# A change to a kernel

A Trainium2 kernel in raw Bass. Each change is traced through the code before it is run; then its result is given, and at the end why.

## The inputs

From the reference program:

~~~python
D_MODEL = 1024
BATCH = 1
SEQ = 512
DEPTH = 1
PLE_DIM = 256
MLA_HEADS = 4
QK_NOPE_DIM = 128
QK_ROPE_DIM = 64
QK_HEAD_DIM = QK_NOPE_DIM + QK_ROPE_DIM
V_HEAD_DIM = 128
Q_LORA_RANK = 256
KV_LORA_RANK = 128
ROPE_THETA = 10000.0
MLA_WIDTH = MLA_HEADS * V_HEAD_DIM
Q_BLOCK = 128
MLSTM_HEADS = 4
MLSTM_HEAD_DIM = 128
MLSTM_WIDTH = MLSTM_HEADS * MLSTM_HEAD_DIM
CONV_WIDTH = 4
CHUNK = 64
D_MIX = MLA_WIDTH + MLSTM_WIDTH
IN_SIZES = (Q_LORA_RANK, KV_LORA_RANK, QK_ROPE_DIM, MLSTM_WIDTH, MLSTM_WIDTH, MLSTM_WIDTH, MLSTM_WIDTH, MLSTM_HEADS, MLSTM_HEADS)
D_IN = sum(IN_SIZES)
D_FF = ((8 * D_MODEL + 3 * 256 - 1) // (3 * 256)) * 256
EPS = 1e-6
DIFF_HEADS = 4
DIFF_HEAD_DIM = 64
DIFF_WIDTH = DIFF_HEADS * 2 * DIFF_HEAD_DIM
FOX_HEADS = 8
FOX_HEAD_DIM = 64
FOX_WIDTH = FOX_HEADS * FOX_HEAD_DIM
MIX_WIDTH = DIFF_WIDTH + FOX_WIDTH
IN_COLS = 3 * DIFF_WIDTH + 3 * FOX_WIDTH + FOX_HEADS
D_FF_2 = 4 * D_MODEL
N_BUCKETS = 32
MAX_DISTANCE = 128
NEG = -1e30
def setup_inputs(seed=0):
    out = dict(first_inputs(seed))
    for name, value in second_inputs(seed + 1).items():
        if name != "x":
            out[name + "_2"] = value
    return out
def setup_inputs(seed=0):
    import zlib
    import numpy as np
    out = dict(_drawn_inputs(seed))
    spreads = {}
    factors = {'q_norm': 4.841,
     'kv_norm': 2.756,
     'conv_b': 14.835,
     'gate_bias_i': 200.0,
     'b_f_2': 48.032,
     'lam_q1_2': 200.0,
     'lam_k1_2': 4.229,
     'lam_q2_2': 120.336,
     'lam_k2_2': 21.592,
     'subln_g_2': 2.743,
     'mlstm_norm': 5.226}
    for name, (base, spread) in spreads.items():
        noise = np.random.default_rng([zlib.crc32(name.encode()), seed]).standard_normal(out[name].shape)
        drawn = base * np.exp(spread * noise) if base else spread * noise
        out[name] = __import__('jax').numpy.asarray(drawn.astype(out[name].dtype))
    for name, factor in factors.items():
        out[name] = (out[name] * factor).astype(out[name].dtype)
    return out
~~~

## The kernel

This version passes the check below. Parts that the changes do not touch are left out, as marked.

~~~python
import math
from contextlib import ExitStack
import numpy as np
import concourse.bass as bass
from concourse import mybir
F32 = mybir.dt.float32
F32R = mybir.dt.float32r
I32 = mybir.dt.int32
ALU = mybir.AluOpType
ACT = mybir.ActivationFunctionType
AXIS_X = mybir.AxisListType.X
P = 128
S = 512
ST = S // P
D = 1024
KD = D // P
EPS = 1e-6
NEG = -1e30
Q_RANK, KV_RANK, ROPE, NOPE, MLA_V, MLA_H = 256, 128, 64, 128, 128, 4
ML_H, ML_D, ML_W, TAPS = 4, 128, 512, 4
# ... lines 21 to 25 left out
C_MK, C_MV, C_MO, C_MI = (C_MQ + n * ML_W for n in (1, 2, 3, 4))
# ... lines 27 to 30 left out
DF_H, DF_D, FX_H, FX_D = 4, 64, 8, 64
W2 = 512
# ... lines 33 to 35 left out
DF_SCALE = DF_D ** -0.5
FX_SCALE = FX_D ** -0.5
BUCKETS, MAX_DISTANCE = 32, 128
BIAS_W = 3 * P
DOWN = 2.0 ** -32
CLAMP = 2.0 ** 58
OVERFLOWS = 2.0 ** 28.5
SLAB = 8
PHASES = [("mv", 4), ("gates1", 1), ("mq", 4), ("mk", 4), ("mo0", 1), ("mo1", 1), ("mo2", 1), ("mo3", 1),
# ... lines 45 to 52 stand in the diff
for _name, _n in PHASES:
    SLAB0[_name] = NSLABS
    NSLABS += _n
COLS, NCOLS = {}, 0
for _name, _n in [("attn_pre_norm", 8), ("attn_post_norm", 8), ("ffn_pre_norm", 8), ("ffn_post_norm", 8),
# ... lines 58 to 61 left out
    COLS[_name] = NCOLS
# ... lines 63 to 74 stand in the diff
SPLITS = ([f"mv{t}" for t in range(ST)] + [f"mq{h}" for h in range(4)] + [f"mk{h}" for h in range(4)] + ["r"]
          + ["cq0", "cq1", "ckv", "kpe0", "kpe1", "qpe0", "qpe1"] + [f"v{t}" for t in range(ST)]
# ... lines 77 to 80 left out
SPLIT_NO = {name: n for n, name in enumerate(SPLITS)}
# ... lines 82 to 91 stand in the diff
_s = _e = _u = _h = 0
for _name in ATTN:
# ... lines 94 to 97 left out
    _h += HEADS[_name]
# ... lines 99 to 105 stand in the diff
A_QPE_H, A_QPE_L, A_KH, A_KL, A_KPE_H, A_KPE_L, A_VH, A_VL = (SET + n for n in (8, 10, 12, 16, 20, 21, 22, 26))
ARENA = SET + 30
PROB, MO, TMP, SSUM, SQ, RSTD, NTILES = 0, 4, 8, 10, 11, 13, 14
RANK_SQ = (PROB + 3, SQ + 1, MO + 2)
POS, TURNS = MO, MO + 1
SIN, COS = POS, TURNS
PT_BANKS, STAT_BANK = (3, 4), 7
# ... lines 113 to 116 left out
def at_head(a, step, lag):
    h = (step - lag) // ST
    return h if step >= lag and (step - lag) % ST == 0 and h < HEADS[a] - (a == "ml") else None
def first_turn(it):
    return isinstance(it, int) and it == 0
def plan_psum(sem):
    uses, freed = {}, {}
    def use(key, bank, full, free, turns=1, step=0):
        uses[key] = (bank, freed.get(bank), full)
        freed[bank] = (free[0], free[1] + (turns - 1) * step)
    def slab(name, n=0):
        return (sem.slab_used, SLAB0[name] + n + 1)
    def split(name):
        return (sem.operand_lo, SPLIT_NO[name] + 1)
    def stat(name, used, value, bank_of=STAT_BANK):
        n = NORM_NO[name]
# ... lines 133 to 139 stand in the diff
            use(key, STAT_BANK, slab(key), (sem.gate_in, int(key[2]) + 1))
        else:
            use(key, STAT_BANK, slab(key), (sem.projected, PROJECTED.index(key) + 1))
    def attention(a, tail=None):
        per, _ = PER_UNIT[a]
        for step in range(HEADS[a] * ST + LAG_TAIL[a]):
# ... lines 146 to 153 stand in the diff
                if a == "ml" and j == 1:
# ... lines 155 to 162 left out
                free = {"ml": (sem.sq_done, SQ0.get(f"ml{u // ST}", 0) + 1), "df": (sem.ctx_scaled, u // ST + 1)}
# ... lines 164 to 174 left out
    use("bias", STAT_BANK, (sem.bias_ready, 1), (sem.bias_row, 1))
# ... lines 176 to 178 left out
    use("kpe", 3, slab("kpe"), (sem.rope_read, 1))
    stat("cq", sem.rank_scaled, 2)
    stat("ckv", sem.rank_scaled, 3, 4)
# ... lines 182 to 197 left out
        use(("first", "glu", i), i, (sem.slab_used, SLAB0["glu"] + GROUP), glu_free(i))
# ... lines 199 to 205 left out
    for m in range(KD):
        use(("ple", m), (3, 4, 5, 6, 0, 1, 3, 4)[m], (sem.slab_used, SLAB0["ple"] + max(GROUP, m + 1)), (sem.ple_sigmoid, m + 1))
    for t in range(ST):
        use(f"dv{t}", t, slab("dv", 3), split(f"dv{t}"))
# ... lines 210 to 222 stand in the diff
        if half == 0:
            for i in range(GROUP):
                use(("first", "up", i), (0, 1, 4, 5)[i], (sem.slab_used, SLAB0["up_0"] + GROUP), (sem.relu_done, i + 1))
# ... lines 226 to 234 left out
class Semaphores:
    def __init__(self, new):
        self.slab_hi = new("slab_hi")
        self.slab_lo = new("slab_lo")
        self.slab_used = new("slab_used")
# ... lines 240 to 246 left out
        self.sq_done = new("sq_done")
        self.ssum_done = new("ssum_done")
        self.stat_ready = new("stat_ready")
        self.root_done = new("root_done")
        self.rstd_done = new("rstd_done")
        self.spread_ready = new("spread_ready")
        self.rstd_copied = new("rstd_copied")
        self.u_hi = new("u_hi")
        self.u_lo = new("u_lo")
# ... lines 256 to 258 left out
        self.out_copied = new("out_copied")
# ... lines 260 to 270 left out
        self.operand_hi = new("operand_hi")
# ... lines 272 to 283 left out
        self.ctx_scaled = new("ctx_scaled")
        self.head_normed = new("head_normed")
        self.mix_hi = new("mix_hi")
        self.mix_lo = new("mix_lo")
# ... lines 288 to 306 left out
        self.projected = new("projected")
# ... lines 308 to 315 left out
        self.forget_row = new("forget_row")
# ... lines 317 to 322 left out
        self.half_added = new("half_added")
# ... lines 324 to 329 stand in the diff
    with ExitStack() as ctx:
# ... lines 331 to 338 stand in the diff
        w_hi, w_lo = sb("w_hi", [P, 2, SLAB * P], F32R), sb("w_lo", [P, 2, SLAB * P], F32R)
        square = sb("square", [P, 3, P], F32)
        square_r = sb("square_r", [P, 3, P], F32R)
        cols = sb("cols", [P, NCOLS], F32)
# ... lines 343 to 349 stand in the diff
        root_table = sb("root_table", [P, 1], F32)
        sub_gain = sb("sub_gain", [P, 1], F32)
        lam_inv = sb("lam_inv", [P, 1], F32)
        bank = [ctx.enter_context(nc.psum_tensor(f"bank{n}", [P, S], F32)) for n in range(8)]
        ident = square[:, 0]
        ident_r, mask_r, flip_r = (square_r[:, n] for n in range(3))
        def t(n):
            return tiles[:, n]
        def ar(n):
            return arena[:, n]
        def col(name, n=0):
            return cols[:, COLS[name] + n:COLS[name] + n + 1]
        sem = Semaphores(lambda name: ctx.enter_context(nc.semaphore(name)))
        uses = plan_psum(sem)
        slab_loaded = [ctx.enter_context(nc.semaphore(f"slab_loaded{n}")) for n in range(2)]
        x_loaded = [ctx.enter_context(nc.semaphore(f"x_loaded{k}")) for k in range(KD)]
        def full(eng, key, it=0, step=0):
            b, _, (filled, value) = uses[key]
            eng.wait_ge(filled, at(value, it, step))
            return bank[b]
# ... lines 370 to 457 left out
        def _(pe):
            def claim(key):
                b, before, _ = uses[key]
                if before:
                    pe.wait_ge(*before)
                return bank[b]
            def three(o, ws, xs, first, last):
                pe.matmul(o, ws[0], xs[0], start=first, stop=False)
                pe.matmul(o, ws[0], xs[1], start=False, stop=False)
                return pe.matmul(o, ws[1], xs[0], start=False, stop=last)
            def slab(n, slot, blk, width=P):
                return [w[:, slot, blk * P:blk * P + width] for w in (w_hi, w_lo)]
            def arrived(name, n=0, it=0, step=0):
                s = SLAB0[name] + n
                pe.wait_ge(sem.slab_lo, at(s + 1, it, step))
                return s % 2
            def u(k):
                return u_hi[:, k], u_lo[:, k]
            def pair(hi, lo, rows=slice(0, P), cols_=slice(0, S)):
                return arena[rows, hi, cols_], arena[rows, lo, cols_]
            def u_ready(r, k):
                pe.wait_ge(sem.u_lo, KD * r + k + 1)
            def features(key, slot, blk, xs):
                o = claim(key)
                for k, x in enumerate(xs):
                    last = three(o[:, :], slab(0, slot, blk + k), x, k == 0, k == len(xs) - 1)
                return last
# ... lines 485 to 509 left out
            def stat(name):
# ... lines 511 to 526 left out
                for i in range(ST):
                    for n, square_ in enumerate(squares):
                        last = pe.matmul(o[:, i:i + 1], square_[:, i * P:(i + 1) * P], col("one"), start=n == 0, stop=n == len(squares) - 1)
                last.then_inc(sem.stat_ready, 1)
            def spread(name):
                o = claim(("spread", name))
# ... lines 533 to 542 stand in the diff
                    v = step - LAG_PV
                    if 0 <= v < units and v % 2:
                        h, i = v // ST, v % ST
                        b, before, _ = uses[("ctx", a, h)]
# ... lines 547 to 572 left out
                    if 0 <= v < units:
# ... lines 574 to 577 left out
                        for j in range(i + 1):
                            last = pe.transpose(o[:, j * P:(j + 1) * P], tiles[:, src, j * P:(j + 1) * P], ident)
                        last.then_inc(sem.pT_ready, 1)
                    if tail and at_head(a, step, LAG_HEAD + 1) is not None:
                        stat(f"{a}{at_head(a, step, LAG_HEAD + 1)}")
# ... lines 583 to 589 stand in the diff
            tokens("mv", "mv", fresh=0, norm="attn_pre")
            features("gates1", arrived("gates1"), 0, [u(k) for k in range(KD)]).then_inc(sem.slab_used, 1)
# ... lines 592 to 606 left out
            pe.matmul(claim("bias")[0:DF_H, :], rel_bias, onehot, start=True, stop=True).then_inc(sem.bias_ready, 1)
# ... lines 608 to 630 left out
            pe.wait_ge(sem.operand_lo, SPLIT_NO["cq1"] + 1)
# ... lines 632 to 635 left out
            pe.wait_ge(sem.operand_lo, SPLIT_NO["ckv"] + 1)
# ... lines 637 to 639 left out
            for h in range(MLA_H):
                features(f"kn{h}", slot, h, [u(2)]).then_inc(sem.slab_used if h == MLA_H - 1 else sem.keys_ready, 1)
# ... lines 642 to 648 stand in the diff
                w = (i + 1) * P
# ... lines 650 to 725 left out
            def df_score(n, h, i):
# ... lines 727 to 732 left out
                for j in range(2):
# ... lines 734 to 736 left out
                    for part in range(2):
                        pe.matmul(o[:, w - near:w], flip_r, bias_tile(part, h)[:, BIAS_W - near:BIAS_W], start=False, stop=False)
# ... lines 739 to 747 stand in the diff
                if n == 0:
# ... lines 749 to 754 left out
                sel = arena[0:FX_H, SEL + h // 4, (h % 4) * P:(h % 4 + 1) * P]
# ... lines 756 to 763 stand in the diff
                def up(it, half=half, first_loop=first_loop):
                    for i in range(2):
                        slot = arrived(f"up_{half}", i, it, 2)
# ... lines 767 to 803 left out
        def _(act):
# ... lines 805 to 812 left out
            def operand_hi(name, dst, src, scale=1.0):
                nc.scalar.activation(dst, src, ACT.Copy, scale=scale).then_inc(sem.operand_hi, 1)
# ... lines 815 to 821 stand in the diff
                    if n:
                        act.wait_ge(sem.stat_ready, n)
                    dst = t(SSUM)
# ... lines 825 to 841 left out
            def rows_of_factors(name):
                nc.scalar.activation(t(RSTD), full(act, ("spread", name))[:, :], ACT.Copy).then_inc(sem.rstd_copied, 1)
            def tokens_hi(name, dst, norm=None):
# ... lines 845 to 851 stand in the diff
                slots = 4
                for step in range(units + LAG_TAIL[a]):
# ... lines 854 to 860 left out
                    if 0 <= v < units:
                        n = UNIT0[a] + v
                        w = (v % ST + 1) * P
                        o = full(act, ("pT", a, v))
# ... lines 865 to 874 stand in the diff
                    e = EXP0[a] + PER_UNIT[a][1] * n + j
# ... lines 876 to 895 left out
            nc.scalar.activation(l_row, e_row, ACT.Ln, bias=cols[0:ML_H, COLS["one"]:COLS["one"] + 1]).then_inc(sem.gate_log, 1)
# ... lines 897 to 922 left out
            nc.scalar.activation(bias_rows, full(act, "bias")[0:DF_H, :], ACT.Copy).then_inc(sem.bias_row, 1)
# ... lines 924 to 932 left out
                        act.wait_ge(sem.pT_ready, UNIT0["ml"] + ML_H * ST)
# ... lines 934 to 944 left out
                nc.scalar.activation(tiles[:, PROB + exp_slot("ml", n, 0), 0:w], o[:, 0:w], ACT.Exp,
                                     bias=neg_m[:, i * ML_H + h:i * ML_H + h + 1]).then_inc(sem.exp_done, 1)
# ... lines 947 to 956 left out
                        act.wait_ge(sem.head_normed, (0 if a == "ml" else ML_H) + h + 1)
# ... lines 958 to 962 left out
                    act.wait_ge(sem.mix_lo, HEAD0["ml"] + h - 1)
# ... lines 964 to 1071 left out
            def projected_hi(key):
                n, h = PROJECTED.index(key), int(key[2])
                scale = {"dq": DF_SCALE, "fq": FX_SCALE}.get(key[:2], 1.0)
                act.wait_ge(sem.projected, n + 1)
                operand_hi(key, ar((QH if key[1] == "q" else KH) + h), t(TMP), scale)
# ... lines 1077 to 1080 left out
            act.wait_ge(sem.bias_loaded, 16)
# ... lines 1082 to 1109 stand in the diff
            rows_of_factors("mlp_pre_2")
            for half in range(2):
                first = KF1 + half * HALF2
# ... lines 1113 to 1146 left out
        def _(dve):
            steps = [0]
            def link(ins):
                steps[0] += 1
                ins.then_inc(sem.dve_step, 1)
                dve.wait_ge(sem.dve_step, steps[0])
            def tt(o, a, b, op):
                return nc.vector.tensor_tensor(o, a, b, op)
            def stt(o, a, s, b, op0, op1, accum_out=None):
                return nc.vector.scalar_tensor_tensor(o, a, s, b, op0, op1, accum_out=accum_out)
# ... lines 1157 to 1160 left out
            def slab_lo(s, it=0, step=0):
                s += 1
                if isinstance(it, int) and at(s, it, step) >= NSLABS:
                    return
                dve.wait_ge(sem.slab_hi, at(s + 1, it, step))
                low(w_lo[:, s % 2], raw[:, s % 2], w_hi[:, s % 2]).then_inc(sem.slab_lo, 1)
            def operand_lo(name, dst, src, hi, scale=1.0):
                dve.wait_ge(sem.operand_hi, SPLIT_NO[name] + 1)
                low(dst, src, hi, scale).then_inc(sem.operand_lo, 1)
            def split_bank(name, hi, lo, scale=1.0):
# ... lines 1171 to 1177 stand in the diff
                    dve.wait_ge(sem.ssum_done, at(ADD0[name] + before, it, step))
                tt(t(SSUM), t(SSUM), t(SQ + k % 2), ALU.add).then_inc(sem.ssum_done, 1)
            def clear_sum(name):
# ... lines 1181 to 1193 stand in the diff
                dve.wait_ge(sem.u_hi, KD * r + k + 1)
# ... lines 1195 to 1204 left out
            posts = [0]
# ... lines 1206 to 1212 stand in the diff
                    if k >= 2:
# ... lines 1214 to 1230 left out
            def attention(a, normalise, maxima, head, taken, split=None):
                units = HEADS[a] * ST
                for step in range(units + LAG_TAIL[a]):
                    v = step - LAG_LO
                    if 0 <= v < units:
                        n = UNIT0[a] + v
                        w = (v % ST + 1) * P
                        dve.wait_ge(sem.pT_hi, n + 1)
# ... lines 1239 to 1252 stand in the diff
                def run(step):
# ... lines 1254 to 1270 left out
            def one_softmax(a):
                def run(v, e, w):
                    p = tiles[:, PROB + exp_slot(a, v, 0), 0:w]
                    return nc.vector.tensor_scalar(p, p, rowinv[:, e:e + 1], None, ALU.mult)
                return run
# ... lines 1276 to 1337 left out
                    dve.wait_ge(sem.pT_ready, UNIT0["ml"] + ML_H * ST - (key == "cq0"))
# ... lines 1339 to 1366 left out
                    dve.wait_ge(sem.pT_ready, UNIT0["ml"] + v - 1)
                p = tiles[:, PROB + prob_slot("ml", v), 0:w]
                stt(p, o[:, 0:w], 1.0, tiles[:, PROB + exp_slot("ml", v, 0), 0:w], ALU.mult, ALU.mult,
                    accum_out=rowsum[:, e:e + 1]).then_inc(sem.gated, 1)
# ... lines 1371 to 1376 left out
            def mix_low(a, h, r, tile, src):
                dve.wait_ge(sem.mix_hi, HEAD0[a] + h + 1)
                low(arena[r, MIX_LO + tile], src, arena[r, MIX_HI + tile]).then_inc(sem.mix_lo, 1)
# ... lines 1380 to 1466 left out
            def sum_squares(name, norm, slabs, it):
                last_turn = isinstance(it, int) and it == KD // 2 - 1
                for i in range(2):
                    for n in range(slabs):
                        slab_lo(SLAB0[name] + slabs * i + n, it, 2 * slabs)
                    if not (last_turn and i == 1):
                        add_square(norm, i, it, 2, before=1 + i)
# ... lines 1474 to 1535 left out
            def projected(key):
                n = PROJECTED.index(key)
                o = full(dve, key)
                if n:
                    dve.wait_ge(sem.operand_lo, SPLIT_NO[PROJECTED[n - 1]] + 1)
                tt(t(TMP), o[:, :], t(RSTD), ALU.mult).then_inc(sem.projected, 1)
            def projected_lo(key):
                n, h = PROJECTED.index(key), int(key[2])
                scale = {"dq": DF_SCALE, "fq": FX_SCALE}.get(key[:2], 1.0)
                hi, lo = (QH, QL) if key[1] == "q" else (KH, KL)
                operand_lo(key, ar(lo + h), t(TMP), ar(hi + h), scale)
# ... lines 1547 to 1557 left out
                p0, p1 = (tiles[:, PROB + exp_slot("df", v, j), 0:w] for j in range(2))
                link(tt(lam_inv[:, :], rowinv[:, e + 1:e + 2], lam[:, :], ALU.mult))
                link(nc.vector.tensor_scalar(p1, p1, lam_inv[:, 0:1], None, ALU.mult))
                return stt(p0, p0, rowinv[:, e:e + 1], p1, ALU.mult, ALU.subtract)
            def df_head(step):
# ... lines 1563 to 1590 stand in the diff
            stt(a, f, -1.0, f, ALU.mult, ALU.max).then_inc(sem.forget_abs, 1)
            dve.wait_ge(sem.forget_log, 1)
# ... lines 1593 to 1608 stand in the diff
            clear_sum("mlp_post_2")
# ... lines 1610 to 1659 left out
def blocks(w, rows, columns):
    return np.concatenate([w[r * P:(r + 1) * P, c] for r in rows for c in columns], axis=1)
def by_feature(w, columns):
    return [blocks(w, range(k, min(k + SLAB, len(w) // P)), [columns]) for k in range(0, len(w) // P, SLAB)]
def by_token(w, c):
    return [blocks(w, [2 * n, 2 * n + 1], [slice(c, c + S)]) for n in range(KD // 2)]
def by_group(w):
    return by_token(w, 0)
def each_tile(w, c, width):
    return [slab for n in range(c, c + width, P) for slab in by_feature(w, slice(n, n + P))]
def pack(i):
    w = i["w_in"]
    zeros = np.zeros((D, P), np.float32)
    gates1, gates2 = zeros.copy(), zeros.copy()
# ... lines 1674 to 1676 left out
    slabs = by_token(w, C_MV) + by_feature(gates1, slice(0, P))
# ... lines 1678 to 1686 left out
    slabs.append(np.concatenate(pairs, axis=1))
# ... lines 1688 to 1702 left out
    for h in range(4):
# ... lines 1704 to 1711 stand in the diff
            slabs += by_group(i["w_up_2"])
            first = GROUP * P
# ... lines 1714 to 1747 left out
def kernel(**inputs):
# ... lines 1749 to 1766 left out
    args = [nc.dram_tensor(f"in_{name}", a.shape, mybir.dt.from_np(a.dtype), kind="ExternalInput").ap() for name, a in arrays.items()]
    args.append(nc.dram_tensor("out_hT", (D, S), F32, kind="ExternalOutput").ap())
# ... lines 1769 to 1771 left out
~~~

## The check

Each version is built for the chip and then run in the instruction-level simulator with its race detector on. The run must end, and the outputs must be finite and agree with the reference within bounds. A version can fail by a data race, a semaphore race, a deadlock, NaN or inf, wrong values, a read of memory that it has not written, or a refusal by the build. The simulator fills memory that was never written with NaN and refuses most reads of bytes that still belong to an earlier tile.

## Change 1, to the kernel above

~~~diff
--- before.py
+++ after.py
@@ -45,8 +45,8 @@
           ("cq0", 1), ("cq1", 1), ("ckv", 1), ("kpe", 1), ("uqpe", 1), ("ukv", 1),
           ("uq", 1), ("out1", KD), ("glu", 2 * KF1), ("down1", 3 * KD), ("proj", 2), ("ple", KD),
           ("dv", 4), ("dq0", 1), ("dk0", 1), ("dq1", 1), ("dk1", 1), ("dq2", 1), ("dk2", 1), ("dq3", 1), ("dk3", 1),
-          ("fq0", 1), ("fk0", 1), ("fq1", 1), ("fk1", 1), ("gates2", 1), ("fv", 4),
-          ("fq2", 1), ("fk2", 1), ("fq3", 1), ("fk3", 1), ("out2", KD),
+          ("fq0", 1), ("fk0", 1), ("gates2", 1), ("fq1", 1), ("fk1", 1), ("fv", 4),
+          ("fq2", 1), ("fk2", 1), ("fq3", 1), ("fk3", 1), ("out2a", KD // 2), ("out2b", KD // 2),
           ("up_0", HALF2), ("down_0", 2 * KD), ("up_1", HALF2), ("down_1", 2 * KD)]
 GROUP = 4
 SLAB0, NSLABS = {}, 0
@@ -63,12 +63,13 @@
     NCOLS += _n
 NORMS = ([("attn_pre", KD, KD - 1)] + [(f"ml{h}", 1, 0) for h in range(ML_H - 1)] + [("cq", 2, 0), ("ckv", 1, 0), ("ml3", 1, 0)]
          + [("attn_post", KD, KD), ("ffn_pre", KD, KD - 1), ("ffn_post", KD, KD), ("pre_2", KD, KD - 1)]
-         + [(f"df{h}", 1, 0) for h in range(DF_H)]
+         + [("df", DF_H, 0)]
          + [("post_2", KD, KD), ("mlp_pre_2", KD, KD - 1), ("mlp_post_2", KD, KD)])
-NORM_NO, SQ0, ADD0 = {}, {}, {}
+NORM_NO, SQ0, ADD0, RSTD0 = {}, {}, {}, {}
 _sq = _add = 0
 for _n, (_name, _t, _a) in enumerate(NORMS):
     NORM_NO[_name], SQ0[_name], ADD0[_name] = _n, _sq, _add
+    RSTD0[_name] = _n + (DF_H - 1 if "df" in NORM_NO and _name != "df" else 0)
     _sq += _t
     _add += _a
 ADDS = {name: a for name, _, a in NORMS}
@@ -82,10 +83,22 @@
 ATTN = ["ml", "mla", "df", "fx"]
 HEADS = {"ml": ML_H, "mla": MLA_H, "df": DF_H, "fx": FX_H}
 PER_UNIT = {"ml": (2, 1), "mla": (1, 1), "df": (2, 2), "fx": (1, 1)}
-FILLS = {"ml": {0: "mo2", 1: "mo3", 17: "cq0", 18: "cq1", 19: "ckv", 20: "kpe"},
-         "mla": {0: "qn1", 2: "qn2", 4: "qn3"},
-         "df": {0: "dk1", 1: "dq2", 3: "dk2", 5: "dq3", 7: "dk3", 9: "fq0", 13: "fk0", 17: "fq1", 21: "fk1"},
-         "fx": {0: "fq2", 2: "fk2", 10: "fq3", 14: "fk3"}}
+def halves(key, *steps):
+    return {step: (key, n * KD // 2, (n + 1) * KD // 2) for n, step in enumerate(steps)}
+def eighth(m, step):
+    return {step: (f"oa{m}", 0, KD // 2)}
+FILLS = {"ml": {step: (key, 0, KD) for step, key in ((0, "mo2"), (1, "mo3"), (17, "cq0"), (18, "cq1"), (19, "ckv"), (20, "kpe"))},
+         "mla": {0: ("qn1", 0, 2), 2: ("qn2", 0, 2), 4: ("qn3", 0, 2)},
+         "df": (halves("dk1", 0, 1) | halves("dq2", 2, 3) | halves("dk2", 4, 5) | halves("dq3", 6, 7) | halves("dk3", 8, 9)
+                | halves("fq0", 10, 11) | halves("fk0", 12, 13) | halves("gates2", 14, 15) | halves("fq1", 16, 17) | halves("fk1", 18, 19)),
+         "fx": (halves("fq2", 1, 2) | halves("fk2", 4, 5) | halves("fq3", 7, 8) | halves("fk3", 10, 11)
+                | eighth(0, 13) | eighth(1, 16) | eighth(2, 18) | eighth(3, 21) | eighth(4, 24) | eighth(5, 27) | eighth(6, 30) | eighth(7, 33))}
+def fill_begun(a, step):
+    f = FILLS[a].get(step)
+    return f[0] if f and f[1] == 0 else None
+def fill_ended(a, step):
+    f = FILLS[a].get(step)
+    return f[0] if f and (f[2] == KD or f[0][:2] in ("qn", "oa")) else None
 DRAIN = [("ml", step) for step in FILLS["ml"] if step >= HEADS["ml"] * ST]
 PROJECTED = ["dq0", "dk0", "dq1", "dk1", "dq2", "dk2", "dq3", "dk3", "fq0", "fk0", "fq1", "fk1", "fq2", "fk2", "fq3", "fk3"]
 SCORE0, EXP0, UNIT0, HEAD0 = {}, {}, {}, {}
@@ -99,7 +112,8 @@
 NEXP = _e
 LAG_EXP, LAG_NORM, LAG_T, LAG_LO, LAG_PV = 1, 2, 3, 4, 5
 LAG_HEAD = LAG_PV + ST
-LAG_TAIL = {"ml": LAG_PV + 1, "mla": LAG_PV + 1, "df": LAG_HEAD + 2, "fx": LAG_PV + 1}
+LAG_TAIL = {"ml": LAG_PV + 1, "mla": LAG_PV + 1, "df": LAG_PV + 1, "fx": LAG_PV + 1}
+DF_SPREAD_BANKS = (0, 1, 2, 7)
 PAIR_START, PAIR_COLS = (0, 3 * P), 11 * P
 MIX_HI, MIX_LO, SET = 0, 8, 16
 QH, QL, KH, KL, VH, VL, ROWS_HI, ROWS_LO, SEL, BIAS = (SET + n for n in (0, 4, 8, 12, 16, 20, 24, 25, 26, 24))
@@ -133,7 +147,13 @@
         use(("stat", name), bank_of, (sem.stat_ready, n + 1), (sem.root_done, n + 1))
         use(("spread", name), bank_of, (sem.spread_ready, n + 1), (used, value))
     def fill(key):
-        if key[:2] == "qn":
+        if key[:2] == "oa":
+            m = int(key[2])
+            filled = (sem.slab_used, SLAB0["out2a"] + m // 2 + 1) if m % 2 else (sem.part_ready, m // 2 + 1)
+            use(key, STAT_BANK, filled, (sem.part_kept, m + 1))
+        elif key == "gates2":
+            use(key, STAT_BANK, slab(key), (sem.forget_in, 1))
+        elif key[:2] == "qn":
             filled = slab("uq") if key == "qn3" else (sem.operand_filled, int(key[2]))
             use(key, STAT_BANK, filled, split(key))
         elif key[:2] == "mo":
@@ -146,8 +166,8 @@
             if tail and at_head(a, step, LAG_HEAD + 1) is not None:
                 h = at_head(a, step, LAG_HEAD + 1)
                 stat(f"{a}{h}", sem.head_normed, tail + h)
-            if step in FILLS[a] and (a, step) not in DRAIN:
-                fill(FILLS[a][step])
+            if fill_begun(a, step) and (a, step) not in DRAIN:
+                fill(fill_begun(a, step))
         for u in range(HEADS[a] * ST):
             for j in range(per):
                 n = SCORE0[a] + per * u + j
@@ -210,13 +230,17 @@
     stat("pre_2", sem.rstd_copied, 3)
     for n, name in enumerate(("dq0", "dk0", "dq1")):
         use(name, (5, 6, 4)[n], slab(name), (sem.projected, n + 1))
-    attention("df", ML_H + 1)
-    use("gates2", 0, slab("gates2"), (sem.forget_row, 1))
+    attention("df")
+    n = NORM_NO["df"]
+    use(("stat", "df"), STAT_BANK, (sem.stat_ready, n + 1), (sem.root_done, n + 1))
     for t in range(ST):
         use(f"fv{t}", t + 3, slab("fv", 3), split(f"fv{t}"))
+    for h in range(DF_H):
+        use(("spread", f"df{h}"), DF_SPREAD_BANKS[h], (sem.df_spread, h + 1), (sem.head_normed, ML_H + h + 1))
     attention("fx")
-    for i in range(2):
-        use(("out2", i), i, (sem.slab_used, SLAB0["out2"] + i + 1), (sem.out_copied, 2 * KD + i + 1), 4, 2)
+    for m in range(KD):
+        filled = (sem.slab_used, SLAB0["out2b"] + m // 2 + 1) if m % 2 else (sem.rest_ready, m // 2 + 1)
+        use(f"ob{m}", m % 2, filled, (sem.out_summed, m + 1))
     stat("post_2", sem.y_scaled, 3 * KD)
     stat("mlp_pre_2", sem.rstd_copied, 4)
     for half in range(2):
@@ -324,6 +348,13 @@
         self.act_step = new("act_step")
         self.dve_step = new("dve_step")
         self.out_stored = new("out_stored")
+        self.forget_in = new("forget_in")
+        self.part_ready = new("part_ready")
+        self.part_kept = new("part_kept")
+        self.rest_ready = new("rest_ready")
+        self.out_summed = new("out_summed")
+        self.df_spread = new("df_spread")
+        self.df_stat = new("df_stat")
         self.sel_set = new("sel_set")
 def build(nc, xT, pT_in, pos_in, cols_in, square_in, onehot_in, relb_in, stream, out):
     scratch = nc.dram_tensor("bias_rows", [DF_H, S], F32, kind="Internal").ap()
@@ -331,8 +362,12 @@
         def sb(name, shape, dt):
             return ctx.enter_context(nc.sbuf_tensor(name, shape, dt))
         h_sb = sb("residual", [P, KD, S], F32)
+        u_at = nc.sbuf_base
         u_hi, u_lo = sb("u_hi", [P, KD, S], F32R), sb("u_lo", [P, KD, S], F32R)
+        arena_at = nc.sbuf_base
         arena = sb("arena", [P, ARENA, S], F32R)
+        part = nc.alloc_sbuf_tensor_at("part", [P, KD, S], F32, offset=u_at + -u_at % 32)
+        kept = nc.alloc_sbuf_tensor_at("kept", [P, DF_H, S], F32, offset=arena_at + -arena_at % 32 + (MIX_HI + 4) * S * 4)
         tiles = sb("tiles", [P, NTILES, S], F32)
         probsT = sb("probsT", [P, 2, PAIR_COLS], F32R)
         raw = sb("raw_slab", [P, 2, SLAB * P], F32)
@@ -343,7 +378,7 @@
         negmax = sb("negmax", [P, NEXP], F32)
         rowsum = sb("rowsum", [P, NEXP], F32)
         rowinv = negmax
-        rstds = sb("rstds", [P, len(NORMS), ST], F32)
+        rstds = sb("rstds", [P, len(NORMS) + DF_H - 1, ST], F32)
         roots = rstds
         neg_m, exp_m = sb("neg_m", [P, ML_H * ST], F32), sb("exp_m", [P, ML_H * ST], F32)
         lam_prod, lam_exp, lam = sb("lam_prod", [P, 2], F32), sb("lam_exp", [P, 2], F32), sb("lam", [P, 1], F32)
@@ -533,10 +568,27 @@
                 n = NORM_NO[name]
                 pe.wait_ge(sem.rstd_done, n + 1)
                 for i in range(ST):
-                    last = pe.matmul(o[:, i * P:(i + 1) * P], rstds[:, n, i:i + 1].to_broadcast([P, P]), ident, start=True, stop=True)
+                    last = pe.matmul(o[:, i * P:(i + 1) * P], rstds[:, RSTD0[name], i:i + 1].to_broadcast([P, P]), ident, start=True, stop=True)
                 last.then_inc(sem.spread_ready, 1)
-            def projection(key):
-                features(key, arrived(key), 0, [u(k) for k in range(KD)]).then_inc(sem.slab_used, 1)
+            def projection(key, first=0, end=KD):
+                if first == 0:
+                    claim(key)
+                slot, o = arrived(key), bank[uses[key][0]]
+                for k in range(first, end):
+                    last = three(o[:, :], slab(0, slot, k), u(k), k == 0, k == KD - 1)
+                if end == KD:
+                    last.then_inc(sem.slab_used, 1)
+            def fx_fill(key, first, end):
+                if key[:2] != "oa":
+                    projection(key, first, end)
+                    return
+                m = int(key[2])
+                if m == 0:
+                    pe.wait_ge(sem.mix_lo, HEAD0["df"] + DF_H)
+                o, slot = claim(key), arrived("out2a", m // 2)
+                for k in range(KD // 2):
+                    last = three(o[:, :], slab(0, slot, m % 2 * (KD // 2) + k), pair(MIX_HI + k, MIX_LO + k), k == 0, k == KD // 2 - 1)
+                last.then_inc(sem.slab_used if m % 2 else sem.part_ready, 1)
             def attention(a, score, values, tail, fill=projection):
                 units = HEADS[a] * ST
                 for step in range(units + LAG_TAIL[a]):
@@ -583,7 +635,7 @@
                     if tail and at_head(a, step, LAG_HEAD + 3) is not None:
                         spread(f"{a}{at_head(a, step, LAG_HEAD + 3)}")
                     if step in FILLS[a]:
-                        fill(FILLS[a][step])
+                        fill(*FILLS[a][step])
             pe.wait_ge(sem.lambda_product, 1)
             pe.matmul(claim("lambda")[:, 0:2], col("one")[0:DF_D].to_broadcast([DF_D, P]), lam_prod[0:DF_D, :], start=True,
                       stop=True).then_inc(sem.lambda_ready, 1)
@@ -642,7 +694,7 @@
             spread("ml3")
             uq = arrived("uq")
             features("qn0", uq, 0, [u(0), u(1)]).then_inc(sem.first_head, 1)
-            def mla_fill(key):
+            def mla_fill(key, first, end):
                 h = int(key[2])
                 features(key, uq, 2 * h, [u(0), u(1)]).then_inc(sem.slab_used if h == MLA_H - 1 else sem.operand_filled, 1)
             def mla_score(n, h, i):
@@ -739,9 +791,34 @@
                         for far in range(0, w - near, P):
                             pe.matmul(o[:, far:far + P], flip_r, bias_tile(part, h)[:, 0:P], start=False, stop=False)
                     pe.matmul(o[:, i * P:w], ident_r, mask_r, start=False, stop=True).then_inc(sem.score_ready, 1)
-            attention("df", df_score, lambda h, j: pair(VH + j, VL + j, cols_=slice(h * P, (h + 1) * P)), True)
-            features("gates2", arrived("gates2"), 0, [u(k) for k in range(KD)]).then_inc(sem.slab_used, 1)
-            tokens("fv", "fv")
+            attention("df", df_score, lambda h, j: pair(VH + j, VL + j, cols_=slice(h * P, (h + 1) * P)), False)
+            def df_stats():
+                o = claim(("stat", "df"))
+                for h in range(DF_H):
+                    pe.wait_ge(sem.sq_done, SQ0["df"] + h + 1)
+                    for i in range(ST):
+                        last = pe.matmul(o[:, h * ST + i:h * ST + i + 1], t(SQ + h % 2)[:, i * P:(i + 1) * P], col("one"), start=True, stop=True)
+                    last.then_inc(sem.stat_ready if h == DF_H - 1 else sem.df_stat, 1)
+            def df_spreads():
+                pe.wait_ge(sem.rstd_done, NORM_NO["df"] + 1)
+                for h in range(DF_H):
+                    o = claim(("spread", f"df{h}"))
+                    for i in range(ST):
+                        factor = rstds[:, RSTD0["df"] + h, i:i + 1].to_broadcast([P, P])
+                        last = pe.matmul(o[:, i * P:(i + 1) * P], factor, ident, start=True, stop=True)
+                    last.then_inc(sem.df_spread, 1)
+            for n in range(KD // 2):
+                slot = arrived("fv", n)
+                for k in (2 * n, 2 * n + 1):
+                    for i in range(ST):
+                        o = claim(f"fv{i}") if k == 0 else bank[uses[f"fv{i}"][0]]
+                        x = [part_[:, k, i * P:(i + 1) * P] for part_ in (u_hi, u_lo)]
+                        last = three(o[:, :], x, slab(0, slot, (k % 2) * ST, S), k == 0, k == KD - 1)
+                last.then_inc(sem.slab_used, 1)
+                if n == 0:
+                    df_stats()
+                elif n == 1:
+                    df_spreads()
             def fx_score(n, h, i):
                 w = (i + 1) * P
                 o = claim(("score", "fx", n, 0))
@@ -756,8 +833,15 @@
                 pe.matmul(o[:, 0:w], sel, arena[0:FX_H, ROWS_HI, 0:w], start=False, stop=False)
                 pe.matmul(o[:, 0:w], sel, arena[0:FX_H, ROWS_LO, 0:w], start=False, stop=False)
                 pe.matmul(o[:, i * P:w], ident_r, mask_r, start=False, stop=True).then_inc(sem.score_ready, 1)
-            attention("fx", fx_score, lambda h, j: pair(VH + j, VL + j, cols_=slice(h // 2 * P, (h // 2 + 1) * P)), False)
-            output_projection("out2", "post_2", 20)
+            attention("fx", fx_score, lambda h, j: pair(VH + j, VL + j, cols_=slice(h // 2 * P, (h // 2 + 1) * P)), False, fx_fill)
+            pe.wait_ge(sem.mix_lo, 20)
+            for m in range(KD):
+                slot, o = arrived("out2b", m // 2), claim(f"ob{m}")
+                for k in range(KD // 2):
+                    last = three(o[:, :], slab(0, slot, m % 2 * (KD // 2) + k), pair(MIX_HI + 4 + k, MIX_LO + 4 + k), k == 0, k == KD // 2 - 1)
+                last.then_inc(sem.slab_used if m % 2 else sem.rest_ready, 1)
+            stat("post_2")
+            spread("post_2")
             group([("first", "up", i) for i in range(GROUP)], "up_0", 4, "mlp_pre_2")
             for half in range(2):
                 first_loop = 0 if half else GROUP // 2
@@ -815,7 +899,7 @@
             def root(name, width, eps="eps"):
                 n = NORM_NO[name]
                 o = full(act, ("stat", name))
-                nc.scalar.activation(roots[:, n], o[:, 0:ST], ACT.Sqrt, scale=1.0 / width, bias=col(eps)).then_inc(sem.root_done, 1)
+                nc.scalar.activation(roots[:, RSTD0[name]], o[:, 0:ST], ACT.Sqrt, scale=1.0 / width, bias=col(eps)).then_inc(sem.root_done, 1)
             def square_into(name, k, src):
                 n = NORM_NO[name]
                 if k == 0:
@@ -845,7 +929,7 @@
                 if norm:
                     act.wait_ge(sem.rstd_done, NORM_NO[norm] + 1)
                 for i in range(ST):
-                    operand_hi(None, ar(dst + i), full(act, f"{name}{i}")[:, :], rstds[:, NORM_NO[norm], i:i + 1] if norm else 1.0)
+                    operand_hi(None, ar(dst + i), full(act, f"{name}{i}")[:, :], rstds[:, RSTD0[norm], i:i + 1] if norm else 1.0)
             def attention(a, softmax, head, filled=None):
                 units = HEADS[a] * ST
                 per = PER_UNIT[a][1]
@@ -865,10 +949,14 @@
                         if n >= 4:
                             act.wait_ge(sem.ctx_ready, n // 2 - 1)
                         nc.scalar.activation(transposed(0, v % ST), by_key_tile(o, w), ACT.Copy).then_inc(sem.pT_hi, 1)
-                    if step - 1 in FILLS[a]:
-                        filled(FILLS[a][step - 1])
-                    if step in FILLS[a] and a != "mla":
-                        slab_hi(SLAB0[FILLS[a][step]])
+                    if fill_ended(a, step - 1):
+                        filled(fill_ended(a, step - 1))
+                    key = fill_begun(a, step)
+                    if key and key[:2] == "oa":
+                        if int(key[2]) % 2 == 0:
+                            slab_hi(SLAB0["out2a"] + int(key[2]) // 2)
+                    elif key and a != "mla":
+                        slab_hi(SLAB0[key])
                     head(step)
             def softmax_exp(a):
                 def run(n, h, i, j):
@@ -1082,28 +1170,49 @@
             for b in range(DF_H):
                 operand_hi(f"bias{b}", bias_tile(0, b), tiles[:, MO + b, 0:BIAS_W])
             projected_hi("dq1")
-            def df_ctx(h):
-                act.wait_ge(sem.ctx_scaled, h + 1)
-                square_into(f"df{h}", 0, t(SQ + h % 2))
-            attention("df", softmax_exp("df"), normed_head("df", 0, df_ctx), projected_hi)
-            slab_hi(SLAB0["gates2"])
+            def df_filled(key):
+                if key != "gates2":
+                    projected_hi(key)
+            attention("df", softmax_exp("df"), lambda step: None, df_filled)
             slab_hi(SLAB0["fv"])
             act.wait_ge(sem.forget_abs, 1)
             e_row, l_row = tiles[0:FX_H, PROB + 1], tiles[0:FX_H, PROB + 2]
             nc.scalar.activation(e_row, e_row, ACT.Exp, scale=-1.0).then_inc(sem.act_step, 1)
             act.wait_ge(sem.act_step, 2)
             nc.scalar.activation(l_row, e_row, ACT.Ln, bias=cols[0:FX_H, COLS["one"]:COLS["one"] + 1]).then_inc(sem.forget_log, 1)
+            for h in range(DF_H):
+                act.wait_ge(sem.ctx_scaled, h + 1)
+                if h >= 2:
+                    act.wait_ge(sem.df_stat, h - 1)
+                nc.scalar.activation(t(SQ + h % 2), kept[:, h], ACT.Square).then_inc(sem.sq_done, 1)
             slab_hi(SLAB0["fv"] + 1)
+            n = NORM_NO["df"]
+            o = full(act, ("stat", "df"))
+            all_roots = roots[:, RSTD0["df"]:RSTD0["df"] + DF_H].rearrange("p h n -> p (h n)")
+            nc.scalar.activation(all_roots, o[:, 0:DF_H * ST], ACT.Sqrt, scale=1.0 / P, bias=col("eps_down")).then_inc(sem.root_done, 1)
             act.wait_ge(sem.forget_cum, 1)
             operand_hi("ncum", arena[0:FX_H, ROWS_HI], tiles[0:FX_H, PROB + 3])
-            for n in range(2, 4):
-                slab_hi(SLAB0["fv"] + n)
+            slab_hi(SLAB0["fv"] + 2)
+            for h in range(DF_H):
+                act.wait_ge(sem.head_normed, ML_H + h + 1)
+                nc.scalar.activation(ar(MIX_HI + h), t(TMP + h % 2), ACT.Copy).then_inc(sem.mix_hi, 1)
+            slab_hi(SLAB0["fv"] + 3)
             tokens_hi("fv", VH, "pre_2")
-            attention("fx", softmax_exp("fx"), plain_head("fx", fx_rows), projected_hi)
+            def fx_filled(key):
+                if key[:2] != "oa":
+                    projected_hi(key)
+                    return
+                m = int(key[2])
+                nc.scalar.activation(part[:, m], full(act, key)[:, :], ACT.Copy).then_inc(sem.part_kept, 1)
+            attention("fx", softmax_exp("fx"), plain_head("fx", fx_rows), fx_filled)
             nc.scalar.activation(root_table[:, :], col("one"), ACT.Sqrt)
-            copy_and_square("out2", "post_2", 1, 0)
-            with act.Fori(1, KD // 2) as it:
-                copy_and_square("out2", "post_2", 1, it)
+            for m in range(KD):
+                if m % 2 == 0:
+                    slab_hi(SLAB0["out2b"] + m // 2)
+                act.wait_ge(sem.out_summed, m + 1)
+                if m >= 2:
+                    act.wait_ge(sem.ssum_done, ADD0["post_2"] + m)
+                nc.scalar.activation(t(SQ + m % 2), t(m), ACT.Square).then_inc(sem.sq_done, 1)
             root("post_2", D)
             pre_hi(4, lambda k: act.wait_ge(sem.h_done, 3 * KD + k + 1), SLAB0["up_0"], "mlp_pre_2", "ln_mlp_pre_2")
             slab_hi(SLAB0["up_0"] + GROUP)
@@ -1171,7 +1280,7 @@
                 operand_lo(name, ar(lo), bank[uses[name][0]][:, :], ar(hi), scale)
             def tokens_lo(name, hi, lo, norm=None):
                 for i in range(ST):
-                    split_bank(f"{name}{i}", hi + i, lo + i, rstds[:, NORM_NO[norm], i:i + 1] if norm else 1.0)
+                    split_bank(f"{name}{i}", hi + i, lo + i, rstds[:, RSTD0[norm], i:i + 1] if norm else 1.0)
             def add_square(name, k, it=0, step=0, before=0):
                 dve.wait_ge(sem.sq_done, at(SQ0[name] + k + 1, it, step))
                 if before or not isinstance(it, int):
@@ -1181,13 +1290,14 @@
                 dve.wait_ge(sem.stat_ready, NORM_NO[name])
                 nc.vector.memset(t(SSUM), 0.0).then_inc(sem.ssum_done, 1)
             def inverse_root(name):
-                n = NORM_NO[name]
-                dve.wait_ge(sem.root_done, n + 1)
-                ins = nc.vector.reciprocal(rstds[:, n], roots[:, n])
-                if name.startswith("df"):
-                    link(ins)
-                    ins = stt(rstds[:, n], rstds[:, n], 1.0 / OVERFLOWS, rstds[:, n], ALU.is_gt, ALU.mult)
-                ins.then_inc(sem.rstd_done, 1)
+                n = RSTD0[name]
+                dve.wait_ge(sem.root_done, NORM_NO[name] + 1)
+                if name != "df":
+                    nc.vector.reciprocal(rstds[:, n], roots[:, n]).then_inc(sem.rstd_done, 1)
+                    return
+                every = rstds[:, n:n + DF_H].rearrange("p h n -> p (h n)")
+                link(nc.vector.reciprocal(every, every))
+                stt(every, every, 1.0 / OVERFLOWS, every, ALU.is_gt, ALU.mult).then_inc(sem.rstd_done, 1)
             def rstd(name):
                 return full(dve, ("spread", name))
             def pre_lo(k, r, s, norm=None, gain=None):
@@ -1206,7 +1316,10 @@
             def post_norm(name, gain, then):
                 factor = rstd(name)
                 p = posts[0] * KD
-                dve.wait_ge(sem.out_copied, p + KD)
+                if name == "post_2":
+                    dve.wait_ge(sem.out_summed, KD)
+                else:
+                    dve.wait_ge(sem.out_copied, p + KD)
                 done = (posts[0] + (posts[0] > 1)) * KD
                 posts[0] += 1
                 def scaled(k):
@@ -1239,14 +1352,19 @@
                         low(transposed(1, v % ST), by_key_tile(bank[uses[("pT", a, v)][0]], w),
                             transposed(0, v % ST)).then_inc(sem.pT_lo, 1)
                     normalise(step, units)
-                    if step - 1 in FILLS[a] and taken:
-                        taken(FILLS[a][step - 1])
+                    key = fill_ended(a, step - 1)
+                    if key and taken:
+                        taken(key)
                     if maxima and step < units:
                         maxima(step)
-                    if step - 1 in FILLS[a] and split:
-                        split(FILLS[a][step - 1])
-                    if step in FILLS[a] and a != "mla":
-                        slab_lo(SLAB0[FILLS[a][step]])
+                    if key and split:
+                        split(key)
+                    key = fill_begun(a, step)
+                    if key and key[:2] == "oa":
+                        if int(key[2]) % 2 == 0:
+                            slab_lo(SLAB0["out2a"] + int(key[2]) // 2)
+                    elif key and a != "mla":
+                        slab_lo(SLAB0[key])
                     head(step)
             def row_maxima(a):
                 per = PER_UNIT[a][1]
@@ -1563,28 +1681,25 @@
                 h = at_head("df", step, LAG_HEAD)
                 if h is not None:
                     o = full(dve, ("ctx", "df", h))
-                    link(nc.vector.tensor_scalar(t(SQ + h % 2), o[:, :], DOWN, CLAMP, ALU.mult, ALU.min))
-                    nc.vector.tensor_scalar(t(SQ + h % 2), t(SQ + h % 2), -CLAMP, None, ALU.max).then_inc(sem.ctx_scaled, 1)
-                h = at_head("df", step, LAG_HEAD + 2)
-                if h is not None:
-                    inverse_root(f"df{h}")
-                h = at_head("df", step, LAG_HEAD + 3)
-                if h is not None:
-                    factor = rstd(f"df{h}")
-                    stt(t(TMP + 1), t(SQ + h % 2), sub_gain[:, 0:1], factor[:, :], ALU.mult, ALU.mult).then_inc(sem.head_normed, 1)
-                h = at_head("df", step, LAG_HEAD + 4)
-                if h is not None:
-                    mix_low("df", h, slice(0, P), h, t(TMP + 1))
-            attention("df", softmax("df", differential), row_maxima("df"), df_head, projected, projected_lo)
-            slab_lo(SLAB0["gates2"])
+                    link(nc.vector.tensor_scalar(kept[:, h], o[:, :], DOWN, CLAMP, ALU.mult, ALU.min))
+                    nc.vector.tensor_scalar(kept[:, h], kept[:, h], -CLAMP, None, ALU.max).then_inc(sem.ctx_scaled, 1)
+            rows = slice(0, FX_H)
+            raw_f = tiles[rows, TMP + 1]
+            def df_taken(key):
+                if key != "gates2":
+                    projected(key)
+                    return
+                tt(raw_f, full(dve, key)[rows, :], tiles[rows, RSTD], ALU.mult).then_inc(sem.forget_in, 1)
+            def df_split(key):
+                if key != "gates2":
+                    projected_lo(key)
+            attention("df", softmax("df", differential), row_maxima("df"), df_head, df_taken, df_split)
             dve.wait_ge(sem.ctx_ready, UNIT0["fx"] // 2)
             set_selectors()
-            rows = slice(0, FX_H)
-            a, l, f, zero = tiles[rows, PROB + 1], tiles[rows, PROB + 2], tiles[rows, PROB + 3], tiles[rows, SQ]
+            a, l, f, zero = tiles[rows, PROB + 1], tiles[rows, PROB + 2], tiles[rows, PROB + 3], tiles[rows, SSUM]
             c = COLS["b_f_2"]
-            o = full(dve, "gates2")
-            link(tt(f, o[rows, :], tiles[rows, RSTD], ALU.mult))
-            nc.vector.tensor_scalar(f, f, cols[rows, c:c + 1], None, ALU.add).then_inc(sem.forget_row, 1)
+            dve.wait_ge(sem.forget_in, 1)
+            nc.vector.tensor_scalar(f, raw_f, cols[rows, c:c + 1], None, ALU.add).then_inc(sem.forget_row, 1)
             nc.vector.memset(zero, 0.0)
             slab_lo(SLAB0["fv"])
             dve.wait_ge(sem.forget_row, 1)
@@ -1593,16 +1708,39 @@
             link(stt(a, f, 0.0, l, ALU.min, ALU.subtract))
             nc.vector.tensor_tensor_scan(f, zero, a, 0.0, ALU.add, ALU.subtract).then_inc(sem.forget_cum, 1)
             slab_lo(SLAB0["fv"] + 1)
+            inverse_root("df")
             operand_lo("ncum", arena[rows, ROWS_LO], f, arena[rows, ROWS_HI])
-            for n in range(2, 4):
-                slab_lo(SLAB0["fv"] + n)
+            slab_lo(SLAB0["fv"] + 2)
+            def df_normed(h):
+                dve.wait_ge(sem.df_spread, h + 1)
+                factor = bank[DF_SPREAD_BANKS[h]]
+                stt(t(TMP + h % 2), kept[:, h], sub_gain[:, 0:1], factor[:, :], ALU.mult, ALU.mult).then_inc(sem.head_normed, 1)
+            df_normed(0)
+            df_normed(1)
+            for h in range(DF_H):
+                mix_low("df", h, slice(0, P), h, t(TMP + h % 2))
+                if h + 2 < DF_H:
+                    dve.wait_ge(sem.mix_lo, HEAD0["df"] + h + 1)
+                    df_normed(h + 2)
+            slab_lo(SLAB0["fv"] + 3)
             tokens_lo("fv", VH, VL, "pre_2")
-            attention("fx", softmax("fx", one_softmax("fx")), row_maxima("fx"), plain_head("fx", fx_rows), projected, projected_lo)
+            def fx_taken(key):
+                if key[:2] != "oa":
+                    projected(key)
+            def fx_split(key):
+                if key[:2] != "oa":
+                    projected_lo(key)
+            attention("fx", softmax("fx", one_softmax("fx")), row_maxima("fx"), plain_head("fx", fx_rows), fx_taken, fx_split)
             clear_sum("post_2")
-            sum_squares("out2", "post_2", 1, 0)
-            with dve.Fori(1, KD // 2 - 1) as it:
-                sum_squares("out2", "post_2", 1, it)
-            sum_squares("out2", "post_2", 1, KD // 2 - 1)
+            for m in range(KD):
+                if m % 2 == 0:
+                    slab_lo(SLAB0["out2b"] + m // 2)
+                o = full(dve, f"ob{m}")
+                if m == 0:
+                    dve.wait_ge(sem.part_kept, KD)
+                tt(t(m), o[:, :], part[:, m], ALU.add).then_inc(sem.out_summed, 1)
+                if m:
+                    add_square("post_2", m - 1, before=m)
             inverse_root("post_2")
             post_norm("post_2", "ln_attn_post_2", lambda k: pre_lo(k, 4, SLAB0["up_0"], "mlp_pre_2", "ln_mlp_pre_2"))
             slab_lo(SLAB0["up_0"] + GROUP)
@@ -1704,8 +1842,10 @@
         slabs += each_tile(w, h * P, P) + each_tile(w, W2 + h * P, P)
     gates2[:, 0:FX_H] = w[:, 6 * W2:6 * W2 + FX_H]
     fox = [each_tile(w, 3 * W2 + h * P, P) + each_tile(w, 4 * W2 + h * P, P) for h in range(4)]
-    slabs += fox[0] + fox[1] + by_feature(gates2, slice(0, P)) + by_token(w, 5 * W2) + fox[2] + fox[3]
-    slabs += each_tile(i["w_out_2"], 0, D)
+    slabs += fox[0] + by_feature(gates2, slice(0, P)) + fox[1] + by_token(w, 5 * W2) + fox[2] + fox[3]
+    for half in range(2):
+        for m in range(0, KD, 2):
+            slabs.append(np.concatenate([blocks(i["w_out_2"], range(4 * half, 4 * half + 4), [slice(n * P, (n + 1) * P)]) for n in (m, m + 1)], axis=1))
     for half in range(2):
         first = half * FF2 // 2
         if half == 0:
~~~

### Trace

1. Hunks in order.
   - `PHASES`: `gates2` moves before `fq1`; `out2` becomes `out2a` and `out2b`, 4 slabs each.
   - `NORMS`: four `df{h}` entries become one `("df", DF_H, 0)`; `RSTD0` is new.
   - `FILLS`: (key, first, end) triples, with `fill_begun` and `fill_ended`.
   - `LAG_TAIL["df"]` is 6; `DF_SPREAD_BANKS` is new.
   - `plan_psum`: new fills, `("stat","df")`, df spreads on banks 0, 1, 2, 7, and `ob{m}` on banks 0 and 1.
   - Seven semaphores; `part` laid over `u_hi`; `kept` over arena tiles 4 to 7; the shape expression of `rstds` changed.
   - PE: half projections, `fx_fill`, `df_stats`, `df_spreads`, a split out2.
   - ACT and DVE: the matching work, `inverse_root("df")`, `df_normed`, and sums into `t(m)`.
   - `pack`: gates2 moved, w_out_2 split by row halves.

2. Do slabs and pack agree? `fox[0] + by_feature(gates2...) + fox[1] + by_token` follows fq0, fk0, gates2, fq1, fk1, fv. An out2 slab holds 4 row blocks for n = m, then 4 for m+1; PE reads block `m % 2 * (KD // 2) + k`. For m = 3, k = 2 that is block 6 of slab 1, row block 2, columns of tile 3. `NSLABS` is unchanged, 4 + 4 for 8. The split closes.

3. Do the half fills preserve the slab pipeline? For `dk1`, step 0 claims and runs k = 0..3; step 1 runs k = 4..7 and increments `slab_used`. `fill_begun` fires at step 0, `fill_ended` at step 1, so at step 2 DVE takes the bank, and ACT `t(TMP)` after it. The last df fill, `fk1`, ends at 19, is taken at 20, and the loop has 16 + 6 = 22 steps. For fx, `oa7` stands at step 33 and the loop runs to 37. `ml` triples (key, 0, KD) both begin and end; `qn` ends by name. No fill is lost.

4. Is the last df head still reached with the shorter tail? `at_head("df", 21, 9)` gives (21 - 9) // 4 = 3, and step 21 is the last of 22. `ctx_scaled` reaches 4.

5. `kept` lies on MIX_HI tiles 4 to 7, which fx heads write later. ACT waits `sem.head_normed, ML_H + h + 1` for h up to 3 before attention fx, and head_normed is incremented by the instruction that last reads `kept[:, h]`. The overlap is ordered. The aliased tensor calls' own signature is not printed, so no finding rests on it.

6. `part` overlies `u_hi`. Its first write, `part[:, 0]`, follows `part_ready` 1, incremented by a PE matmul issued after `fk3` at steps 10 and 11. The Trainium skill's tensor engine page says matmuls start and complete in program order, so earlier reads of `u_hi` are done.

7. Df statistics. ACT squares h = 0 and 1 into SQ, SQ + 1 after `ctx_scaled`; h = 2 waits `df_stat` 1 and h = 3 waits 2, so the PE reader is finished. Columns h*4 to h*4+3 of bank 7 are distinct closed groups. `stat_ready`, `root_done` and `rstd_done` each rise by one for df. `zero` moved to SSUM, which avoids SQ; nothing in the df statistic reads SSUM.

8. Does the fv section block? PE fv trip 0 needs slab fv0, prepared by `slab_lo(SLAB0["fk1"])`. `df_stats` then needs ACT's squares, which follow `forget_log`; `forget_abs` comes from DVE after `slab_lo(SLAB0["fv"])`, needing `slab_hi` of fv+1, which ACT issues first. Trip 1 uses fv+1. `df_spreads` waits rstd_done 12, given by DVE after `slab_lo(fv+1)`, whose hi half waits for fv0 used. Every wait there has an earlier producer.

9. TMP traffic: df_normed(2) writes TMP after `dve.wait_ge(sem.mix_lo, HEAD0["df"] + 1)`, and mix_low 0 itself waits `mix_hi`, so ACT's read is done. `raw_f` in TMP + 1 is consumed before df_normed(1), under the forget_row wait.

10. Out2: DVE m = 0 waits `rest_ready` 1 and `part_kept` 8, then writes `t(0)`. ACT squares it after `out_summed` 1. At m = 2 ACT waits `ssum_done` ADD0 + 2, the clear plus the add of square 0. Seven adds plus the clear make the 8 of `("post_2", KD, KD)`. This also holds.

11. Now the spread counter. In the plan, `use(("spread", name), bank_of, (sem.spread_ready, n + 1), (used, value))` with `n = NORM_NO[name]`. In PE's `spread`, one `last.then_inc(sem.spread_ready, 1)` per call. Numbers: attn_pre 0, ml0 to ml2 1 to 3, cq 4, ckv 5, ml3 6, attn_post 7, ffn_pre 8, ffn_post 9, pre_2 10, df 11, post_2 12.
   Does df still add its one? `df_spreads` ends each head with `last.then_inc(sem.df_spread, 1)`; attention df is called with tail False, so `spread(f"df...")` is never called. Neither touches `spread_ready`.
   Thus after pre_2 the count is 11, and `spread("post_2")` brings it to 12.

12. Who waits? DVE `post_norm("post_2", ...)` begins with `factor = rstd(name)`, which is `full(dve, ("spread", "post_2"))`, a wait for spread_ready >= 13.
   Could another increment supply it? The next spread in order is mlp_pre_2, needing squares of `h`, hence `h_done`, hence this post_norm. PE goes on to `group(... "up_0" ...)`, whose u tiles come from `pre_hi(4, ...)`, which waits `h_done` 3*KD + k + 1, also from DVE.
   Could the older norms give a surplus? Before the change the same n + 1 rule had exactly one spread per norm; a surplus would have let readers pass before the bank was filled. Some spread calls lie in left-out lines, but those lines are unchanged.

13. Other counters keyed by `NORM_NO` were tested in step 7; `head_normed` and `rstd_copied` use their own totals and keep them. Only `spread_ready` loses a step.

14. Weighing: steps 2 to 10 close on the printed lines. Step 12 holds on every schedule: DVE waits for 13, 12 arrive, and ACT and PE wait on DVE. The forecast is a hang in the post-norm after the second output projection, before any output is complete.

Verdict before the run: it deadlocks (chance of passing: 4 in 100).

### Result

The version deadlocked.

~~~text
DeadlockException: Deadlock detected!
simulate(): machine quiescent with 10 timeline(s) still parked — deadlock:
  Core 0: PE waits for DVE, DVE waits for PE.
  The program has branches, so an instruction said to be still to come may never run.
  Core 0: PE is stuck at I-4565 (EventSemaphore, just before kernel.py:500): u_lo (Sem118) is 32 and must be >= 33. DVE I-9288 (TensorScalarPtr, kernel.py:1265) would add 1, but comes 4 instructions after I-9282, where DVE is stuck; 7 more instructions would add to it.
  Core 0: DVE is stuck at I-9282 (EventSemaphore, just before kernel.py:1265): spread_ready (Sem115) is 12 and must be >= 13. PE I-4691 (Matmult, kernel.py:571) would add 1, but comes 113 instructions after I-4565, where PE is stuck; 1 more instruction would add to it.
  Core 0: ACT is stuck at I-6995 (Activation, kernel.py:919): h_done (Sem119) is 24 and must be >= 25. DVE I-9285 (TensorTensor, kernel.py:1263) would add 1, but comes 2 instructions after I-9282, where DVE is stuck; 11 more instructions would add to it.
  Core 0: SP is stuck at I-9727 (FusedRegOps, just before kernel.py:442): slab_lo (Sem101) is 144 and must be >= 145. DVE I-9300 (Tenso
~~~

## Trying a fix

Steps 11 and 12 found the reported fault: DVE is stuck in post_norm at spread_ready 12 against 13, with PE at u_lo 32 and ACT at h_done 24 behind it. Increments on df_spread replaced df's one step. `out_summed` also took the 8 steps that `out2` had given `out_copied`.

~~~diff
--- before.py
+++ after.py
@@ -241,5 +241,5 @@
     for m in range(KD):
         filled = (sem.slab_used, SLAB0["out2b"] + m // 2 + 1) if m % 2 else (sem.rest_ready, m // 2 + 1)
-        use(f"ob{m}", m % 2, filled, (sem.out_summed, m + 1))
+        use(f"ob{m}", m % 2, filled, (sem.out_copied, 2 * KD + m + 1))
     stat("post_2", sem.y_scaled, 3 * KD)
     stat("mlp_pre_2", sem.rstd_copied, 4)
@@ -807,4 +807,6 @@
                         factor = rstds[:, RSTD0["df"] + h, i:i + 1].to_broadcast([P, P])
                         last = pe.matmul(o[:, i * P:(i + 1) * P], factor, ident, start=True, stop=True)
+                        if h == DF_H - 1 and i == 0:
+                            last.then_inc(sem.spread_ready, 1)
                     last.then_inc(sem.df_spread, 1)
             for n in range(KD // 2):
@@ -1210,5 +1212,5 @@
                 if m % 2 == 0:
                     slab_hi(SLAB0["out2b"] + m // 2)
-                act.wait_ge(sem.out_summed, m + 1)
+                act.wait_ge(sem.out_copied, 2 * KD + m + 1)
                 if m >= 2:
                     act.wait_ge(sem.ssum_done, ADD0["post_2"] + m)
@@ -1317,8 +1319,5 @@
                 factor = rstd(name)
                 p = posts[0] * KD
-                if name == "post_2":
-                    dve.wait_ge(sem.out_summed, KD)
-                else:
-                    dve.wait_ge(sem.out_copied, p + KD)
+                dve.wait_ge(sem.out_copied, p + KD)
                 done = (posts[0] + (posts[0] > 1)) * KD
                 posts[0] += 1
@@ -1739,5 +1738,5 @@
                 if m == 0:
                     dve.wait_ge(sem.part_kept, KD)
-                tt(t(m), o[:, :], part[:, m], ALU.add).then_inc(sem.out_summed, 1)
+                tt(t(m), o[:, :], part[:, m], ALU.add).then_inc(sem.out_copied, 1)
                 if m:
                     add_square("post_2", m - 1, before=m)
~~~

One df step on a separate matmul makes spread_ready 12 before post_2 brings 13. The eight DVE sums raise out_copied from 16 to 24, the total that the unchanged later code had before the change. DVE has waited for 16 first, and ACT waits for 24 before it goes on, so increments from two engines stay ordered. The new risk is that shared counter; a hidden error in the overlays or in left-out lines could still show. Chance of passing: 84 in 100.

The patched version passed the check.

The patched version passed (it was not run on a chip). This agrees with the spread count: the extra step cures the deadlock, adds no wait and keeps the whole change. Lowering the planned values after df by one would be another place. The claims about `out_copied` have some support in the printed lines: the removed `out2` plan runs that counter from 2*KD + 1 to 24. Whether a wait on `out_copied` still follows `post_2` rests on left-out lines. No message showed `out_copied` short, and its hunks were not tested alone.

## Why change 1 failed

The rule comes from the code: `stat` in `plan_psum` plans every spread it is given as `(sem.spread_ready, n + 1)` with `n = NORM_NO[name]`, so each norm has to add exactly one to `spread_ready`. Before the change each df head was a norm of its own and ended in a call of `spread`, which added that one. A chip would hang too: the count is in the program, and the Trainium skill's page on hangs names unsatisfiable semaphore waits as a cause.

The trace in hindsight. The forecast was right: the first version hung in the post-norm after the second output projection. Steps 11 and 12 decided it, and both hold.

Step 8's "whose hi half waits for fv0 used" rests on the left-out body of `slab_hi`. Step 12 relied on left-out spread calls giving no surplus; the printed count confirms it. Step 13's "Only `spread_ready` loses a step" holds for the counters keyed by `NORM_NO`: by the removed `out2` plan the second output projection raised `out_copied` by eight, and in the changed version its sums raise `out_summed` instead, with the printed waits moved along. The simulator reached post_2, so the fv section of step 8 does not block there. The patched version passes with its data movement and arithmetic as steps 2 to 10 describe them; in step 10's lines only the counter that announces the sums has changed, from `out_summed` to `out_copied`. That supports those steps for the simulator only.

To carry over. When several per-item events are merged or moved to a new semaphore, check every counter whose wait values are computed from a shared index such as `NORM_NO`, or from a running count such as `posts`. Either each index that stays in the numbering still gives that counter the increments planned for it, or the later wait values are changed to match; with fewer increments than planned the count falls short of the later waits, and with a surplus readers can pass too early.
